# A change to a kernel

A Trainium2 kernel in raw Bass. Each change is traced through the code before it is run; then its result is given, and at the end why.

## The inputs

From the reference program:

~~~python
D_MODEL = 1024
BATCH = 1
SEQ = 2048
DEPTH = 1
DEC_BATCH = 1
DEC_SEQ = 32
PAST_LEN = 4096
CHUNK = 64
Q_BLOCK = 2 * CHUNK
HEAD_DIM = 64
D_R = D_MODEL // 2
D_F = D_MODEL - D_R
D_MIX = D_R + D_F
RWKV_HEADS = D_R // HEAD_DIM
FOX_HEADS = D_F // HEAD_DIM
DECAY_LORA = 64
A_LORA = 64
G_LORA = 128
RWKV_COLS = 3 * D_R + DECAY_LORA + A_LORA + G_LORA
FOX_COLS = 3 * D_F + FOX_HEADS + D_F
IN_COLS = RWKV_COLS + FOX_COLS
SHIFT = 2
N_EXPERTS = 32
N_GROUPS = 4
EXPERTS_PER_GROUP = N_EXPERTS // N_GROUPS
TOP_K = 2
D_EXPERT = D_MODEL // 2
MOE_BLOCK = 128
ALPHA = (2 * DEPTH) ** 0.25
BETA = (8 * DEPTH) ** -0.25
FORGET_BIAS = 3.0
LN_EPS = 1e-5
GN_EPS = 64e-5
QK_EPS = 1e-6
SCALE = HEAD_DIM ** -0.5
kernel_name = 'hybrid_rwkv7_fox_grouped_moe_stream_step'
~~~

The reference program's inputs, by name, type and shape:

~~~text
x_prompt: float32 [1, 2048, 1024]
x_sample: float32 [1, 32, 1024]
cache_fox_k: float32 [1, 1, 4096, 8, 64]
cache_fox_v: float32 [1, 1, 4096, 8, 64]
cache_fox_logf: float32 [1, 1, 4096, 8]
state_rwkv: float32 [1, 1, 8, 64, 64]
state_rwkv_shift: float32 [1, 1, 1, 1792]
w_in: float32 [1, 1024, 3848]
rwkv_mu: float32 [1, 1792]
rwkv_w0: float32 [1, 512]
rwkv_w2: float32 [1, 64, 512]
rwkv_a0: float32 [1, 512]
rwkv_a2: float32 [1, 64, 512]
rwkv_g2: float32 [1, 128, 512]
rwkv_k_k: float32 [1, 512]
rwkv_k_a: float32 [1, 512]
rwkv_r_k: float32 [1, 8, 64]
rwkv_lnx_w: float32 [1, 512]
rwkv_lnx_b: float32 [1, 512]
fox_b_f: float32 [1, 8]
fox_q_g: float32 [1, 64]
fox_k_g: float32 [1, 64]
w_out: float32 [1, 1024, 1024]
ln1_g: float32 [1, 1024]
ln1_b: float32 [1, 1024]
ln2_g: float32 [1, 1024]
ln2_b: float32 [1, 1024]
router_w: float32 [1024, 32]
router_b: float32 [32]
moe_w1: float32 [1, 32, 1024, 512]
moe_w3: float32 [1, 32, 1024, 512]
moe_w2: float32 [1, 32, 512, 1024]
~~~

## The kernel

This version passes the check below. Parts that the changes do not touch are left out, as marked.

~~~python
from contextlib import ExitStack
import concourse.bass as bass
from concourse import mybir
F32 = mybir.dt.float32
I32 = mybir.dt.int32
U32 = mybir.dt.uint32
ALU = mybir.AluOpType
ACT = mybir.ActivationFunctionType
AX_X = mybir.AxisListType.X
P = 128
D = 1024
KD = D // P
SEQ = 2048
NEW = 32
PAST = 4096
NT = SEQ // P
TILES = NT + 1
ROWS = TILES * P
HEADS = 8
DH = 64
DG = HEADS * DH
# ... lines 22 to 26 left out
EXPERTS = 32
GROUPS = 4
PER_GROUP = EXPERTS // GROUPS
DE = D // 2
TOKENS = SEQ + NEW
HALF_ROWS = P // 2
HALF_BLOCKS = (2 * TOKENS + EXPERTS * (HALF_ROWS - 1)) // HALF_ROWS
BLOCKS = HALF_BLOCKS // 2
ALPHA = 2.0 ** 0.25
LN_EPS = 1e-5
GN_EPS = 64e-5
QK_EPS = 1e-6
# ... lines 39 to 44 stand in the diff
        assert len(set(names)) == len(names)
    def begin(self, eng):
        eng.nop().then_inc(self.sem, self.ahead * len(self.names))
    def done(self, name):
        assert self.names[self.at % len(self.names)] == name, (self.names[self.at % len(self.names)], name)
        self.at += 1
        return self.sem, 1
    def after(self, name, t):
        return self.sem, (t + self.ahead) * len(self.names) + self.names.index(name) + 1
def hold(eng, sem):
    eng.sem_inc(sem, 1)
def begin_stores(eng, stored, per_tile=16):
# ... lines 57 to 60 left out
        for slot in (0, 1):
            tile(2 * j + slot, slot, j)
    tile(NT, 0, NT // 2, **last)
def constants(nc, ctx):
    keep = {}
    def sb(name, shape, dt=F32):
        keep[name] = ctx.enter_context(nc.sbuf_tensor(name, shape, dt))
        return keep[name]
    ready = ctx.enter_context(nc.semaphore("constants_ready"))
    keep["constants_ready"] = ready
    ident, ones, upto, before, after = (sb(n, [P, P]) for n in ("ident", "ones", "upto", "before", "after"))
    halves, causal = sb("halves", [P, P]), sb("causal", [P, P])
    sb("expert_id", [P, EXPERTS])
    sb("group_of", [P, EXPERTS])
    sb("expert", [P, TILES, 2])
    sb("logits", [P, TILES, EXPERTS])
    sb("gate", [P, TILES, 2])
    sb("rank", [P, TILES, 2])
    sb("counts", [P, EXPERTS])
    sb("row", [P, TILES, 2], I32)
    sb("frame_of", [P, BLOCKS], I32)
# ... lines 82 to 109 left out
            step(pool.tensor_copy(keep["expert_id"][:, :], ids[:, 0, :]))
            step(pool.tensor_copy(keep["group_of"][:, :], ids[:, 1, :]))
# ... lines 112 to 118 left out
def fox_projection(nc, io, keep):
    with ExitStack() as ctx:
        def sb(name, shape, dt=F32):
            return ctx.enter_context(nc.sbuf_tensor(name, shape, dt))
        def sem(name):
            return ctx.enter_context(nc.semaphore(name))
        psum = [ctx.enter_context(nc.psum_tensor(f"fp{b}", [P, 512], F32)) for b in range(8)]
        X, Q, K, V, G, S, T = psum[0:2], psum[2], psum[3], psum[4], psum[5], psum[6], psum[7]
# ... lines 127 to 129 left out
        bf = sb("f_bf", [P, HEADS])
# ... lines 131 to 161 left out
        block = ctx.enter_context(nc.Block())
# ... lines 163 to 206 left out
        def _(pool):
            pool.wait_ge(*xpe.after("xT1", NT - 2))
            pool.memset(x[:, 0, :], 0.0).then_inc(pool_ready, 1)
# ... lines 210 to 356 left out
        def sb(name, shape, dt=F32):
            return ctx.enter_context(nc.sbuf_tensor(name, shape, dt))
        def sem(name):
            semaphores.append(nc.alloc_semaphore(name=name))
            return semaphores[-1]
        PA, PB, CA, CB = (ctx.enter_context(nc.psum_tensor(f"rp_{n}", [P, 2, 512], F32)) for n in ("pa", "pb", "ca", "cb"))
        w = keep["w_rwkv"]
        w2 = sb("r_w2", [P, DG])
# ... lines 365 to 398 left out
        earlier = sb("r_earlier", [P, 2, C])
# ... lines 400 to 409 left out
        pool_held, held, pe_held = sem("r_pool_held"), sem("r_held"), sem("r_pe_held")
# ... lines 411 to 453 left out
        def eight(tile, at=0):
# ... lines 455 to 461 left out
        def over(ap, n=P):
            return ap.unsqueeze(2).broadcast_to([P, ap.shape[1], n])
        CROSSED = [(e, (e + turn) % 2, p) for turn in (0, 1) for p in range(PAIRS) for e in (0, 1)]
        block = ctx.enter_context(nc.Block())
# ... lines 466 to 561 left out
            def tile(t, slot, j, first=False, following=True):
                if isinstance(t, int) and t == NT - 2:
                    eng.wait_ge(*pre.after("xT1", NT - 2))
                    eng.memset(x[:, 0, :], 0.0).then_inc(pad_zeroed, 1)
                if following:
                    prepare(t + 1, 1 - slot, j + slot)
# ... lines 568 to 998 left out
            eng.tensor_tensor(eye[:, :], keep["ident"][:, 0:C], keep["ident"][:, C:P], ALU.add).then_inc(eye_made, 1)
            for c in (0, 1):
                h = half_of(c)
                eng.tensor_copy(earlier[h, 0, :], keep["before"][h, h])
                eng.tensor_copy(earlier[h, 1, :], keep["upto"][h, h])
                eng.tensor_copy(later[h, :], keep["after"][h, h])
# ... lines 1005 to 1045 left out
                    ins = eng.tensor_tensor_scan(out=cum[:, p, 1:P + 1], data0=keep["ones"][:, :], data1=ld[:, p, :],
                                                 initial=0.0, op0=ALU.mult, op1=ALU.add)
# ... lines 1048 to 1098 left out
                def row(m, n=C):
                    return m.unsqueeze(1).broadcast_to([P, HEADS, n])
# ... lines 1101 to 1239 left out
        def sb(name, shape, dt=F32):
            return ctx.enter_context(nc.sbuf_tensor(name, shape, dt))
        def sem(name):
            return ctx.enter_context(nc.semaphore(name))
# ... lines 1244 to 1250 left out
        score = [[ctx.enter_context(nc.psum_tensor(f"a_score{c}{e}", [P, 512], F32)) for e in (0, 1)] for c in (0, 1)]
        turned = [ctx.enter_context(nc.psum_tensor(f"a_turned{b}", [P, 512], F32)) for b in range(3)]
# ... lines 1253 to 1262 left out
        total = sb("a_total", [P, 4, 2, 4])
# ... lines 1264 to 1271 left out
        scored = sem("a_scored")
# ... lines 1273 to 1326 left out
        steps = list(schedule())
# ... lines 1328 to 1370 left out
        block = ctx.enter_context(nc.Block())
# ... lines 1372 to 1589 left out
        def sb(name, shape, dt=F32):
            return ctx.enter_context(nc.sbuf_tensor(name, shape, dt))
        def sem(name):
            return ctx.enter_context(nc.semaphore(name))
        turned = [ctx.enter_context(nc.psum_tensor(f"c_turned{a}", [P, 512], F32)) for a in range(PAIRS)]
        score = [[ctx.enter_context(nc.psum_tensor(f"c_score{s}{g}", [P, 512], F32)) for g in (0, 1)] for s in (0, 1)]
# ... lines 1596 to 1599 left out
        pick = sb("c_pick", [HEADS, 2, P])
# ... lines 1601 to 1609 left out
        total = sb("c_total", [P, 2, 4])
# ... lines 1611 to 1627 left out
        scored = sem("c_scored")
# ... lines 1629 to 1639 left out
        block = ctx.enter_context(nc.Block())
# ... lines 1641 to 1865 left out
def normalise(eng, dve, held, act_after, z, stats, mv, std, t):
    for half in (0, 1):
        ins = eng.bn_stats(stats[:, half, :], z[:, half * 512:(half + 1) * 512])
    ins.then_inc(*dve.done("stats"))
# ... lines 1870 to 1875 left out
    eng.reciprocal(mv[:, 3:4], std).then_inc(*dve.done("rstd"))
    eng.wait_ge(*dve.after("rstd", t))
    eng.tensor_scalar(z, z, mv[:, 0:1], mv[:, 3:4], ALU.subtract, ALU.mult).then_inc(*dve.done("norm"))
def mix(nc, io, keep):
    with ExitStack() as ctx:
        def sb(name, shape, dt=F32):
            return ctx.enter_context(nc.sbuf_tensor(name, shape, dt))
        def sem(name):
            return ctx.enter_context(nc.semaphore(name))
# ... lines 1885 to 1887 left out
        SC = ctx.enter_context(nc.psum_tensor("m_SC", [P, 512], F32))
# ... lines 1889 to 1896 left out
        z = sb("m_z", [P, D])
# ... lines 1898 to 1904 stand in the diff
        held = sem("m_held")
# ... lines 1906 to 1908 left out
        pe = Steps(sem("m_pe_steps"), ["hT0", "hT1", "score"])
        act = Steps(sem("m_act_steps"), ["std", "hT0", "hT1", "score"])
        dve = Steps(sem("m_dve_steps"), ["z0", "z1", "stats", "mv", "eps", "rstd", "norm", "gain", "out"])
# ... lines 1912 to 1921 stand in the diff
            begin_stores(sp, stored)
            def loads(t, slot, x_src, rows=P):
                sp.dma_start(ry[:, slot, :, :], io["ryT"][:, :, bass.ds(t * P, P)].rearrange("a p t -> p a t"))\
                  .then_inc(loaded[slot], 16)
                sp.dma_start(og[:, slot, :], io["og"][bass.ds(t * P, P), :]).then_inc(loaded[slot], 16)
                sp.dma_start(x[0:rows, slot, :], x_src).then_inc(loaded[slot], 16)
            def store(t, slot):
                sp.wait_ge(*dve.after("out", t))
                sp.dma_start(io["h"][bass.ds(t * P, P), :], h[:, slot, :]).then_inc(stored[slot], 16)
            loads(0, 0, io["x_prompt"][0, 0:P, :])
# ... lines 1932 to 1937 stand in the diff
                for slot in (0, 1):
# ... lines 1939 to 1950 left out
        def _(eng):
# ... lines 1952 to 1957 stand in the diff
        def _(eng):
            mpe.begin(eng)
            pe.begin(eng)
            ident = keep["ident"][:, :]
            def product(t, slot, turn):
# ... lines 1963 to 1979 left out
            def tile(t, slot, j):
                eng.wait_ge(*dve.after("out", t))
                for half in (0, 1):
                    eng.wait_ge(*act.after(f"hT{half}", t - 1))
                    for k in range(4):
                        c = 4 * half + k
                        mm = eng.transpose(HT[half][:, k * P:(k + 1) * P], h[:, slot, c * P:(c + 1) * P], ident)
# ... lines 1987 to 1995 stand in the diff
        @block.scalar
        def _(eng):
            mact.begin(eng)
            act.begin(eng)
            def product(t, slot, turn):
                eng.wait_ge(*mpe.after("fT", t))
                eng.wait_ge(*mpe.after("m", t - 1))
                eng.copy(fT[:, :, :], FT[:, :].rearrange("p (a t) -> p a t", a=PAIRS)).then_inc(*mact.done("fT"))
            def tile(t, slot, j):
                eng.wait_ge(*dve.after("eps", t))
                eng.activation(std[:, :], mv[:, 2:3], ACT.Sqrt).then_inc(*act.done("std"))
                for half in (0, 1):
                    eng.wait_ge(*pe.after(f"hT{half}", t))
                    eng.wait_ge(*pe.after("score", t - 1))
# ... lines 2010 to 2019 stand in the diff
            def product(t, slot, turn):
                eng.wait_ge(loaded[slot], 48 * (turn + 1))
                eng.wait_ge(*mpe.after("fT", t - 1))
                eng.tensor_tensor(f[:, :].unsqueeze(1), keep["fy"][:, bass.ds(t, 1), :], og[:, slot, :].unsqueeze(1),
                                  ALU.mult).then_inc(*mdve.done("f"))
            def tile(t, slot, j):
# ... lines 2026 to 2034 left out
                normalise(eng, dve, held, act.after("std", t), z[:, :], stats, mv, std[:, :], t)
                eng.wait_ge(*dve.after("norm", t))
# ... lines 2037 to 2148 stand in the diff
            return ctx.enter_context(nc.sbuf_tensor(name, shape, dt))
        def sem(name):
            return ctx.enter_context(nc.semaphore(name))
        frames = ctx.enter_context(nc.psum_tensor("d_frames", [P, 512], F32))
        ci = sb("d_ci", [P, EXPERTS], I32)
        nb = sb("d_nb", [P, EXPERTS])
        end, first = sb("d_end", [P, EXPERTS]), sb("d_first", [P, EXPERTS])
        N2 = 2 * TILES
        eq = sb("d_eq", [P, N2, EXPERTS])
        base = sb("d_base", [P, N2])
# ... lines 2159 to 2171 stand in the diff
            n = [0]
            def at(ins):
# ... lines 2174 to 2185 stand in the diff
            at(eng.tensor_tensor(eq[:, :, :], eq[:, :, :], first[:, :].unsqueeze(1).broadcast_to([P, N2, EXPERTS]),
                                 ALU.mult))
            at(eng.tensor_reduce(base[:, :], eq[:, :, :], AX_X, ALU.add))
            row = keep["row"][:, :, :].rearrange("p n i -> p (n i)")
# ... lines 2190 to 2196 left out
            for i, by in ((0, -float(BLOCKS)), (1, float(HALF_ROWS))):
                at(eng.scalar_tensor_tensor(out=partf[:, i, :], in0=second[:, :], scalar=by, in1=partf[:, i, :],
# ... lines 2199 to 2241 stand in the diff
            return ctx.enter_context(nc.sbuf_tensor(name, shape, dt))
        def sem(name):
            return ctx.enter_context(nc.semaphore(name))
        KE = DE // P
        XT = [ctx.enter_context(nc.psum_tensor(f"e_XT{b}", [P, 512], F32)) for b in range(2)]
        H1 = ctx.enter_context(nc.psum_tensor("e_H1", [P, 512], F32))
# ... lines 2248 to 2256 stand in the diff
        xT = sb("e_xT", [P, 2, KD, P])
        a = sb("e_a", [P, DE])
# ... lines 2259 to 2271 stand in the diff
        pe = Steps(sem("e_pe_steps"), ["h1", "h3"])
        act = Steps(sem("e_act_steps"), ["a"])
# ... lines 2274 to 2277 left out
        block = ctx.enter_context(nc.Block())
# ... lines 2279 to 2284 left out
        def over_blocks_ahead(eng, body, rest):
# ... lines 2286 to 2292 left out
            rest(BLOCKS - 1, 1, PAIRED - 1)
        def before(s, j):
# ... lines 2295 to 2315 stand in the diff
                    second_row(b + 1, "w1")
# ... lines 2317 to 2322 left out
            def ahead(b, s):
# ... lines 2324 to 2335 stand in the diff
                    ahead(2 * j + s + 2, s)
# ... lines 2337 to 2339 left out
        def _(eng):
            pool.begin(eng)
            def body(b, s, j):
                eng.wait_ge(*xpe.after("xT1", b - 2))
                hold(eng, held)
                eng.tensor_copy(idx[:, s:s + 1], keep["frame_of"][:, bass.ds(b, 1)]).then_inc(*pool.done("idx"))
                eng.wait_ge(*pool.after("idx", b))
                hold(eng, held)
                eng.indirect_dma_start(out=x[:, s, :], out_offset=None, in_=io["h"][:, :],
                                       in_offset=bass.IndirectOffsetOnAxis(ap=idx[:, s:s + 1], axis=0),
                                       bounds_check=ROWS - 1, oob_is_err=False).then_inc(x_loaded[s], 16)
            over_blocks(eng, body)
        @block.tensor
        def _(eng):
# ... lines 2354 to 2356 left out
            ident = keep["ident"][:, :]
# ... lines 2358 to 2366 left out
            def loaded(name, b, s, j):
                eng.wait_ge(first_loaded[name][s], 16 * (j + 1))
                eng.wait_ge(second_loaded[name], 16 * (b + 1))
            def product(name, b, s, j, place):
                w, out = {"h1": (w1, H1), "h3": (w3, H3)}[name]
                for k in range(KD):
                    on, off = k == 0, k == KD - 1
                    eng.matmul(out[lower, :], xT[:, s, k, lower], w[:, SECOND, k, :], start=on, stop=off)
                    mm = eng.matmul(out[upper, :], xT[:, s, k, upper], w[:, bass.ds(place, 1), k, :], start=on, stop=off)
                mm.then_inc(*pe.done(name))
# ... lines 2377 to 2475 left out
def combine(nc, io, keep):
    with ExitStack() as ctx:
        def sb(name, shape, dt=F32):
            return ctx.enter_context(nc.sbuf_tensor(name, shape, dt))
        def sem(name):
            return ctx.enter_context(nc.semaphore(name))
# ... lines 2482 to 2500 left out
        done = Steps(sem("z_done_steps"), ["gain", "out"])
        block = ctx.enter_context(nc.Block())
# ... lines 2503 to 2597 left out
        def _(eng):
            dve.begin(eng)
            done.begin(eng)
            eng.tensor_scalar(scaled[:, :], keep["ident"][:, :], ALPHA, None, ALU.mult).then_inc(scaled_made, 1)
# ... lines 2602 to 2610 left out
            for t in range(TILES):
                s, _ = turn(t)
                eng.wait_ge(*pe.after("sum", t))
                for half in (0, 1):
                    ins = eng.bn_stats(stats[:, s, half, :], Z[s][:, half * HALF:(half + 1) * HALF])
# ... lines 2616 to 2625 left out
def build(nc, io):
    with ExitStack() as ctx:
        keep = constants(nc, ctx)
        for name in ("w_rwkv", "w_out", "sample", "early_keys"):
            keep[name + "_loaded"] = ctx.enter_context(nc.semaphore(name + "_loaded"))
# ... lines 2631 to 2634 left out
        with ExitStack() as inner:
# ... lines 2636 to 2638 left out
            for name, shape in (("c_q", [P, PAIRS, NEW]), ("c_knew", [P, PAIRS, NEW]), ("c_negc", [HEADS, NEW]),
                                ("c_lf", [P, PAST // P, HEADS])):
                keep[name] = inner.enter_context(nc.sbuf_tensor(name, shape, F32))
# ... lines 2642 to 2650 stand in the diff
        'rwkv_lnx_w', 'rwkv_lnx_b', 'fox_b_f', 'fox_q_g', 'fox_k_g', 'w_out', 'ln1_g', 'ln1_b', 'ln2_g', 'ln2_b',
# ... lines 2652 to 2667 left out
    arrays, io = {}, {}
# ... lines 2669 to 2671 left out
        io[name] = nc.dram_tensor(f"in_{name}", a.shape, mybir.dt.from_np(a.dtype), kind="ExternalInput").ap()
    for name, shape, _ in _OUTS:
        io[name] = nc.dram_tensor(f"out_{name}", shape, F32, kind="ExternalOutput").ap()
    for name, shape, dt in _SCRATCH:
        io[name] = nc.dram_tensor(f"scratch_{name}", shape, dt, kind="Internal").ap()
# ... lines 2677 to 2679 left out
~~~

## The check

Each version is built for the chip and then run in the instruction-level simulator with its race detector on. The run must end, and the outputs must be finite and agree with the reference within bounds. A version can fail by a data race, a semaphore race, a deadlock, NaN or inf, wrong values, a read of memory that it has not written, or a refusal by the build. The simulator fills memory that was never written with NaN and refuses most reads of bytes that still belong to an earlier tile.

## Change 1, to the kernel above

~~~diff
--- before.py
+++ after.py
@@ -39,6 +39,7 @@
 SCALE = DH ** -0.5
 DECAY = 0.6065306597126334
 FAR = -1e30
+SECOND = 2
 class Steps:
     def __init__(self, sem, names, ahead=1):
         self.sem, self.names, self.ahead, self.at = sem, names, ahead, 0
@@ -1898,7 +1899,22 @@
         stats, mv, std = sb("m_stats", [P, 2, 6]), sb("m_mv", [P, 4]), sb("m_std", [P, 1])
         h = sb("m_h", [P, 2, D])
         hT = sb("m_hT", [P, KD, P])
+        rb = sb("t_rb", [P, EXPERTS])
+        score, sel, selm, gm, both, rank, base = (sb("t_" + n, [P, TILES, EXPERTS]) for n in (
+            "score", "sel", "selm", "gm", "both", "rank", "base"))
+        top = sb("t_top", [P, TILES, GROUPS, 8])
+        gs, gbest, ebest = (sb("t_" + n, [P, TILES, 8]) for n in ("gs", "gbest", "ebest"))
+        gidx, eidx = sb("t_gidx", [P, TILES, 8], U32), sb("t_eidx", [P, TILES, 8], U32)
+        gid, gsum, ginv = (sb("t_" + n, [P, TILES]) for n in ("gid", "gsum", "ginv"))
+        pick = sb("t_pick", [P, TILES, 2, EXPERTS])
+        prod = sb("t_prod", [P, TILES, 2, EXPERTS])
+        graw = sb("t_graw", [P, TILES, 2])
+        ROUTED = [(0, 4), (4, 8), (8, 12), (12, 15), (15, TILES)]
+        BEFORE, TOTAL = 4 * EXPERTS, 8 * EXPERTS
+        assert all(hi - lo <= 4 for lo, hi in ROUTED)
         weights_loaded = sem("m_weights_loaded")
+        bias_loaded, scored, padded, ranked = sem("t_bias_loaded"), sem("t_scored"), sem("t_padded"), sem("t_ranked")
+        steps, chosen, based, picked, counted = (sem("t_" + n) for n in ("steps", "chosen", "based", "picked", "counted"))
         loaded = [sem(f"m_loaded{s}") for s in (0, 1)]
         stored = [sem(f"m_stored{s}") for s in (0, 1)]
         rest_zeroed, rows_padded = sem("m_rest_zeroed"), sem("m_rows_padded")
@@ -1912,10 +1928,9 @@
         block = ctx.enter_context(nc.Block())
         def ahead_over_tiles(eng, product, tile):
             product(0, 0, 0)
-            with eng.Fori(0, NT // 2) as j:
-                for slot in (0, 1):
-                    product(2 * j + slot + 1, 1 - slot, j + slot)
-                    tile(2 * j + slot, slot, j)
+            for t in range(NT):
+                product(t + 1, (t + 1) % 2, (t + 1) // 2)
+                tile(t, t % 2, t // 2)
             tile(NT, 0, NT // 2)
         @block.sync
         def _(sp):
@@ -1932,6 +1947,7 @@
             loads(1, 1, io["x_prompt"][0, P:2 * P, :])
             with nc.allow_non_contiguous_dma(reason="small rows for all partitions"):
                 sp.dma_start(rw[:, :, :], io["router_w"].rearrange("(c p) n -> p c n", p=P)).then_inc(weights_loaded, 16)
+                sp.dma_start(rb[:, :], io["router_b"].unsqueeze(0).broadcast_to([P, EXPERTS])).then_inc(bias_loaded, 16)
                 sp.dma_start(gain[:, :], io["ln1_g"].broadcast_to([P, D])).then_inc(weights_loaded, 16)
                 sp.dma_start(offset[:, :], io["ln1_b"].broadcast_to([P, D])).then_inc(weights_loaded, 16)
             with sp.Fori(0, NT // 2 - 1) as j:
@@ -1952,6 +1968,8 @@
             eng.memset(keep["fy"][NEW:2 * NEW, NT, :], 0.0).then_inc(rest_zeroed, 1)
             eng.memset(keep["fy"][DH:P, NT, :], 0.0).then_inc(rest_zeroed, 1)
             eng.wait_ge(rest_zeroed, 2)
+            eng.memset(gs[:, :, :], FAR).then_inc(padded, 1)
+            eng.wait_ge(padded, 1)
             eng.wait_ge(*dve.after("z1", NT - 2))
             eng.memset(x[:, 0, :], 0.0).then_inc(rows_padded, 1)
         @block.tensor
@@ -1987,9 +2005,27 @@
                     mm.then_inc(*pe.done(f"hT{half}"))
                 eng.wait_ge(*act.after("hT1", t))
                 eng.wait_ge(*act.after("score", t - 1))
+                for n, (lo, hi) in enumerate(ROUTED):
+                    if t == hi + 2:
+                        eng.wait_ge(counted, n + 1)
                 for c in range(KD):
                     mm = eng.matmul(SC[:, 0:EXPERTS], hT[:, c, :], rw[:, c, :], start=(c == 0), stop=(c == KD - 1))
                 mm.then_inc(*pe.done("score"))
+                for n, (lo, hi) in enumerate(ROUTED):
+                    if t == min(hi + 1, NT):
+                        ranks(n, lo, hi)
+            def ranks(n, lo, hi):
+                eng.wait_ge(picked, n + 1)
+                eng.wait_ge(*act.after("score", min(hi + 1, NT)))
+                if n:
+                    eng.wait_ge(counted, n)
+                for rows, a, z in ((P, lo, min(hi, NT)), (NEW, max(lo, NT), hi)):
+                    if a < z:
+                        at, m = (a - lo) * EXPERTS, (z - a) * EXPERTS
+                        rhs = both[0:rows, a:z, :].rearrange("p t e -> p (t e)")
+                        eng.matmul(SC[:, BEFORE + at:BEFORE + at + m], keep["before"][0:rows, :], rhs, start=True, stop=True)
+                        mm = eng.matmul(SC[:, TOTAL + at:TOTAL + at + m], keep["ones"][0:rows, :], rhs, start=True, stop=True)
+                mm.then_inc(ranked, 1)
             eng.wait_ge(keep["w_out_loaded"], 16)
             eng.wait_ge(weights_loaded, 48)
             ahead_over_tiles(eng, product, tile)
@@ -2010,10 +2046,89 @@
                     eng.copy(hT[:, 4 * half:4 * half + 4, :], HT[half][:, :].rearrange("p (a t) -> p a t", a=4))\
                        .then_inc(*act.done(f"hT{half}"))
                 eng.wait_ge(*pe.after("score", t))
-                eng.copy(keep["logits"][:, bass.ds(t, 1), :], SC[:, 0:EXPERTS].unsqueeze(1)).then_inc(*act.done("score"))
+                eng.copy(keep["logits"][:, t, :], SC[:, 0:EXPERTS]).then_inc(*act.done("score"))
+                for lo, hi in ROUTED:
+                    if t == hi - 1:
+                        eng.wait_ge(*act.after("score", t))
+                        eng.activation(score[:, lo:hi, :], keep["logits"][:, lo:hi, :], ACT.Sigmoid).then_inc(scored, 1)
             ahead_over_tiles(eng, product, tile)
         @block.vector
         def _(eng):
+            count_of = [0]
+            def at(ins):
+                count_of[0] += 1
+                ins.then_inc(steps, 1)
+                eng.wait_ge(steps, count_of[0])
+            def choose(n, lo, hi):
+                m = hi - lo
+                def over(ap, rest):
+                    return ap.unsqueeze(2).broadcast_to([P, m, rest])
+                def row(ap):
+                    return ap.unsqueeze(1).broadcast_to([P, m, EXPERTS])
+                def maxima(done, values, best, index):
+                    for t in range(lo, hi):
+                        eng.max(out=best[:, t, :], in_=values[:, t, :]).then_inc(chosen, 1)
+                    eng.wait_ge(chosen, done + m)
+                    for t in range(lo, hi):
+                        eng.max_index(out=index[:, t, :], in_max=best[:, t, :], in_values=values[:, t, :])\
+                           .then_inc(chosen, 1)
+                    eng.wait_ge(chosen, done + 2 * m)
+                g = slice(lo, hi)
+                eng.wait_ge(scored, n + 1)
+                if n == 0:
+                    eng.wait_ge(bias_loaded, 16)
+                    eng.wait_ge(padded, 1)
+                at(eng.tensor_tensor(sel[:, g, :], score[:, g, :], row(rb[:, :]), ALU.add))
+                for t in range(lo, hi):
+                    for k in range(GROUPS):
+                        ins = eng.max(out=top[:, t, k, :], in_=sel[:, t, k * PER_GROUP:(k + 1) * PER_GROUP])
+                    ins.then_inc(chosen, 1)
+                eng.wait_ge(chosen, 5 * lo + m)
+                at(eng.tensor_tensor(gs[:, g, 0:GROUPS].unsqueeze(3), top[:, g, :, 0:1], top[:, g, :, 1:2], ALU.add))
+                maxima(5 * lo + m, gs, gbest, gidx)
+                at(eng.tensor_copy(gid[:, g], gidx[:, g, 0:1].rearrange("p t o -> p (t o)")))
+                at(eng.tensor_tensor(gm[:, g, :], row(keep["group_of"][:, :]), over(gid[:, g], EXPERTS), ALU.is_equal))
+                at(eng.tensor_scalar(selm[:, g, :], gm[:, g, :], -FAR, FAR, ALU.mult, ALU.add))
+                at(eng.tensor_tensor(gm[:, g, :], gm[:, g, :], sel[:, g, :], ALU.mult))
+                at(eng.tensor_tensor(selm[:, g, :], selm[:, g, :], gm[:, g, :], ALU.add))
+                maxima(5 * lo + 3 * m, selm, ebest, eidx)
+                at(eng.tensor_copy(keep["expert"][:, g, :], eidx[:, g, 0:2]))
+                for i in (0, 1):
+                    at(eng.tensor_tensor(pick[:, g, i, :], row(keep["expert_id"][:, :]),
+                                         keep["expert"][:, g, i:i + 1].broadcast_to([P, m, EXPERTS]), ALU.is_equal))
+                eng.tensor_tensor(both[:, g, :], pick[:, g, 0, :], pick[:, g, 1, :], ALU.add).then_inc(picked, 1)
+                for i in (0, 1):
+                    at(eng.tensor_tensor(prod[:, g, i, :], pick[:, g, i, :], score[:, g, :], ALU.mult))
+                at(eng.tensor_reduce(graw[:, g, :], prod[:, g, :, :], AX_X, ALU.add))
+                at(eng.tensor_tensor(gsum[:, g].unsqueeze(2), graw[:, g, 0:1], graw[:, g, 1:2], ALU.add))
+                at(eng.reciprocal(ginv[:, g], gsum[:, g]))
+                at(eng.tensor_tensor(keep["gate"][:, g, :], graw[:, g, :], over(ginv[:, g], 2), ALU.mult))
+            def count(n, lo, hi):
+                g, m = slice(lo, hi), (hi - lo) * EXPERTS
+                eng.wait_ge(ranked, n + 1)
+                eng.wait_ge(*act.after("score", min(hi + 1, NT)))
+                for t in range(lo, hi):
+                    eng.wait_ge(based, t + 1)
+                    before_t = SC[:, TOTAL + (t - lo) * EXPERTS:TOTAL + (t - lo + 1) * EXPERTS]
+                    after_t = base[:, t + 1, :] if t < NT else keep["counts"][:, :]
+                    eng.tensor_tensor(after_t, base[:, t, :], before_t, ALU.add).then_inc(based, 1)
+                eng.wait_ge(based, hi + 1)
+                eng.tensor_tensor(rank[:, g, :].rearrange("p t e -> p (t e)"), SC[:, BEFORE:BEFORE + m],
+                                  base[:, g, :].rearrange("p t e -> p (t e)"), ALU.add).then_inc(counted, 1)
+                eng.wait_ge(counted, n + 1)
+                for i in (0, 1):
+                    at(eng.tensor_tensor(prod[:, g, i, :], pick[:, g, i, :], rank[:, g, :], ALU.mult))
+                at(eng.tensor_reduce(keep["rank"][:, g, :], prod[:, g, :, :], AX_X, ALU.add))
+            def route_behind(t):
+                for n, (lo, hi) in enumerate(ROUTED):
+                    if hi < TILES and t == hi + 1:
+                        count(n, lo, hi)
+                for n, (lo, hi) in enumerate(ROUTED):
+                    if t == min(hi, NT):
+                        choose(n, lo, hi)
+                if t == NT:
+                    count(len(ROUTED) - 1, *ROUTED[-1])
+            eng.memset(base[:, 0, :], 0.0).then_inc(based, 1)
             mdve.begin(eng)
             dve.begin(eng)
             eng.wait_ge(rest_zeroed, 2)
@@ -2037,112 +2152,28 @@
                 eng.tensor_tensor(z[:, :], z[:, :], gain[:, :], ALU.mult).then_inc(*dve.done("gain"))
                 eng.wait_ge(*dve.after("gain", t))
                 eng.tensor_tensor(h[:, slot, :], z[:, :], offset[:, :], ALU.add).then_inc(*dve.done("out"))
+                route_behind(t)
             eng.wait_ge(weights_loaded, 48)
             ahead_over_tiles(eng, product, tile)
-def route(nc, io, keep):
-    with ExitStack() as ctx:
-        def sb(name, shape, dt=F32):
-            return ctx.enter_context(nc.sbuf_tensor(name, shape, dt))
-        def sem(name):
-            return ctx.enter_context(nc.semaphore(name))
-        before = [ctx.enter_context(nc.psum_tensor(f"t_before{s}", [P, 512], F32)) for s in (0, 1)]
-        total = [ctx.enter_context(nc.psum_tensor(f"t_total{s}", [P, 512], F32)) for s in (0, 1)]
-        rb = sb("t_rb", [P, EXPERTS])
-        score, sel, selm, gm, both, rank, base = (sb("t_" + n, [P, TILES, EXPERTS]) for n in (
-            "score", "sel", "selm", "gm", "both", "rank", "base"))
-        top = sb("t_top", [P, TILES, GROUPS, 8])
-        gs, gbest, ebest = (sb("t_" + n, [P, TILES, 8]) for n in ("gs", "gbest", "ebest"))
-        gidx, eidx = sb("t_gidx", [P, TILES, 8], U32), sb("t_eidx", [P, TILES, 8], U32)
-        gid, gsum, ginv = (sb("t_" + n, [P, TILES]) for n in ("gid", "gsum", "ginv"))
-        pick = sb("t_pick", [P, TILES, 2, EXPERTS])
-        prod = sb("t_prod", [P, TILES, 2, EXPERTS])
-        graw = sb("t_graw", [P, TILES, 2])
-        bias_loaded, scored, padded, ranked = sem("t_bias_loaded"), sem("t_scored"), sem("t_padded"), sem("t_ranked")
-        steps = sem("t_steps")
-        chosen = sem("t_chosen")
-        counted = sem("t_counted")
-        picked = sem("t_picked")
-        block = ctx.enter_context(nc.Block())
-        @block.sync
-        def _(sp):
-            with nc.allow_non_contiguous_dma(reason="one row for all partitions"):
-                sp.dma_start(rb[:, :], io["router_b"].unsqueeze(0).broadcast_to([P, EXPERTS])).then_inc(bias_loaded, 16)
-        @block.gpsimd
-        def _(eng):
-            eng.memset(gs[:, :, :], FAR).then_inc(padded, 1)
-        @block.scalar
-        def _(eng):
-            eng.activation(score[:, :, :], keep["logits"][:, :, :], ACT.Sigmoid).then_inc(scored, 1)
-        @block.tensor
-        def _(eng):
-            eng.wait_ge(picked, 1)
-            cols = NT * EXPERTS
-            for s, (rows, tiles) in enumerate(((P, slice(0, NT)), (NEW, slice(NT, TILES)))):
-                n = (tiles.stop - tiles.start) * EXPERTS
-                rhs = both[0:rows, tiles, :].rearrange("p t e -> p (t e)")
-                eng.matmul(before[s][:, 0:n], keep["before"][0:rows, :], rhs, start=True, stop=True)
-                eng.matmul(total[s][:, 0:n], keep["ones"][0:rows, :], rhs, start=True, stop=True).then_inc(ranked, 1)
-        @block.vector
-        def _(eng):
-            n = [0]
-            def at(ins):
-                n[0] += 1
-                ins.then_inc(steps, 1)
-                eng.wait_ge(steps, n[0])
-            def over(ap, rest):
-                return ap.unsqueeze(2).broadcast_to([P, TILES, rest])
-            def row(ap):
-                return ap.unsqueeze(1).broadcast_to([P, TILES, EXPERTS])
-            def maxima(done, values, best, index):
-                for t in range(TILES):
-                    eng.max(out=best[:, t, :], in_=values[:, t, :]).then_inc(chosen, 1)
-                eng.wait_ge(chosen, done + TILES)
-                for t in range(TILES):
-                    eng.max_index(out=index[:, t, :], in_max=best[:, t, :], in_values=values[:, t, :])\
-                       .then_inc(chosen, 1)
-                eng.wait_ge(chosen, done + 2 * TILES)
-            eng.wait_ge(scored, 1)
-            eng.wait_ge(bias_loaded, 16)
-            at(eng.tensor_tensor(sel[:, :, :], score[:, :, :], row(rb[:, :]), ALU.add))
-            for t in range(TILES):
-                for g in range(GROUPS):
-                    ins = eng.max(out=top[:, t, g, :], in_=sel[:, t, g * PER_GROUP:(g + 1) * PER_GROUP])
-                ins.then_inc(chosen, 1)
-            eng.wait_ge(chosen, TILES)
-            eng.wait_ge(padded, 1)
-            at(eng.tensor_tensor(gs[:, :, 0:GROUPS].unsqueeze(3), top[:, :, :, 0:1], top[:, :, :, 1:2], ALU.add))
-            maxima(TILES, gs, gbest, gidx)
-            at(eng.tensor_copy(gid[:, :], gidx[:, :, 0:1].rearrange("p t o -> p (t o)")))
-            at(eng.tensor_tensor(gm[:, :, :], row(keep["group_of"][:, :]), over(gid[:, :], EXPERTS), ALU.is_equal))
-            at(eng.tensor_scalar(selm[:, :, :], gm[:, :, :], -FAR, FAR, ALU.mult, ALU.add))
-            at(eng.tensor_tensor(gm[:, :, :], gm[:, :, :], sel[:, :, :], ALU.mult))
-            at(eng.tensor_tensor(selm[:, :, :], selm[:, :, :], gm[:, :, :], ALU.add))
-            maxima(3 * TILES, selm, ebest, eidx)
-            at(eng.tensor_copy(keep["expert"][:, :, :], eidx[:, :, 0:2]))
-            for i in (0, 1):
-                at(eng.tensor_tensor(pick[:, :, i, :], row(keep["expert_id"][:, :]),
-                                     keep["expert"][:, :, i:i + 1].broadcast_to([P, TILES, EXPERTS]), ALU.is_equal))
-            eng.tensor_tensor(both[:, :, :], pick[:, :, 0, :], pick[:, :, 1, :], ALU.add).then_inc(picked, 1)
-            for i in (0, 1):
-                at(eng.tensor_tensor(prod[:, :, i, :], pick[:, :, i, :], score[:, :, :], ALU.mult))
-            at(eng.tensor_reduce(graw[:, :, :], prod[:, :, :, :], AX_X, ALU.add))
-            at(eng.tensor_tensor(gsum[:, :].unsqueeze(2), graw[:, :, 0:1], graw[:, :, 1:2], ALU.add))
-            at(eng.reciprocal(ginv[:, :], gsum[:, :]))
-            at(eng.tensor_tensor(keep["gate"][:, :, :], graw[:, :, :], over(ginv[:, :], 2), ALU.mult))
-            eng.wait_ge(ranked, 2)
-            eng.memset(base[:, 0, :], 0.0).then_inc(counted, 1)
-            for t in range(NT):
-                eng.wait_ge(counted, t + 1)
-                eng.tensor_tensor(base[:, t + 1, :], base[:, t, :], total[0][:, t * EXPERTS:(t + 1) * EXPERTS],
-                                  ALU.add).then_inc(counted, 1)
-            eng.wait_ge(counted, TILES)
-            at(eng.tensor_tensor(keep["counts"][:, :], base[:, NT, :], total[1][:, 0:EXPERTS], ALU.add))
-            at(eng.tensor_tensor(rank[:, 0:NT, :].rearrange("p t e -> p (t e)"), before[0][:, :],
-                                 base[:, 0:NT, :].rearrange("p t e -> p (t e)"), ALU.add))
-            at(eng.tensor_tensor(rank[:, NT, :], before[1][:, 0:EXPERTS], base[:, NT, :], ALU.add))
-            for i in (0, 1):
-                at(eng.tensor_tensor(prod[:, :, i, :], pick[:, :, i, :], rank[:, :, :], ALU.mult))
-            at(eng.tensor_reduce(keep["rank"][:, :, :], prod[:, :, :, :], AX_X, ALU.add))
+def expert_loads(sp, io, keep):
+    tiles_of, held = keep["e_weights"], keep["e_sp_held"]
+    first_loaded, second_loaded = keep["e_first_loaded"], keep["e_second_loaded"]
+    def weights(name, e):
+        return io["moe_" + name][0, bass.ds(e, 1)].rearrange("o (p k) n -> p o k n", p=P)
+    def first_row(b, s, *names):
+        e = sp.value_load(keep["block_expert"][0:1, bass.ds(b, 1)], min_val=0, max_val=EXPERTS - 1)
+        place = sp.value_load(keep["block_place"][0:1, bass.ds(b, 1)], min_val=0, max_val=1)
+        fresh = sp.value_load(keep["block_fresh"][0:1, bass.ds(b, 1)], min_val=0, max_val=1)
+        for name in names:
+            sp.dma_start(tiles_of[name][:, bass.ds(place, 1), :, :], weights(name, e), cond=fresh)\
+              .then_inc(first_loaded[name][s], 16)
+    def second_row(b, name):
+        hold(sp, held)
+        e = sp.value_load(keep["block_expert"][0:1, bass.ds(b + BLOCKS, 1)], min_val=0, max_val=EXPERTS - 1)
+        fresh = sp.value_load(keep["block_fresh"][0:1, bass.ds(b + BLOCKS, 1)], min_val=0, max_val=1)
+        sp.dma_start(tiles_of[name][:, SECOND:SECOND + 1, :, :], weights(name, e), cond=fresh)\
+          .then_inc(second_loaded[name], 16)
+    return first_row, second_row
 def dispatch(nc, io, keep):
     with ExitStack() as ctx:
         def sb(name, shape, dt=F32):
@@ -2159,13 +2190,20 @@
         part = sb("d_part", [P, 2, N2], I32)
         partf = sb("d_partf", [P, 2, N2])
         second = sb("d_second", [P, N2])
-        cmp = sb("d_cmp", [1, HALF_BLOCKS, EXPERTS])
+        col_i, col, be_col = sb("d_col_i", [P, 1], I32), sb("d_col", [P, 1]), sb("d_be_col", [P, 1])
+        cmp = sb("d_cmp", [P, EXPERTS])
         be, bf, fresh = (sb("d_" + n, [1, HALF_BLOCKS]) for n in ("be", "bf", "fresh"))
+        turned = sb("d_turned", [BLOCKS, P])
+        blocks_row = ctx.enter_context(nc.psum_tensor("d_blocks_row", [P, 512], F32))
+        frames_back = ctx.enter_context(nc.psum_tensor("d_frames_back", [P, 512], F32))
         count_i, count = sb("d_count_i", [P, P], I32), sb("d_count", [P, P])
         frame_i, frame = sb("d_frame_i", [P, N2], I32), sb("d_frame", [P, N2])
         in_block = sb("d_in_block", [P, N2, BLOCKS])
         in_row = sb("d_in_row", [P, N2, P])
         numbered, steps, marked, placed = sem("d_numbered"), sem("d_steps"), sem("d_marked"), sem("d_placed")
+        ends_known, blocks_turned, blocks_known = sem("d_ends_known"), sem("d_blocks_turned"), sem("d_blocks_known")
+        frames_copied, frames_turned = sem("d_frames_copied"), sem("d_frames_turned")
+        PIECES = [(0, 9), (9, 18), (18, 27), (27, N2)]
         block = ctx.enter_context(nc.Block())
         @block.vector
         def _(eng):
@@ -2174,12 +2212,31 @@
                 n[0] += 1
                 ins.then_inc(steps, 1)
                 eng.wait_ge(steps, n[0])
+            eng.wait_ge(numbered, 3)
+            at(eng.tensor_copy(count[:, :], count_i[:, :]))
+            at(eng.tensor_copy(frame[:, :], frame_i[:, :]))
+            at(eng.tensor_copy(col[:, :], col_i[:, :]))
             at(eng.tensor_scalar(ci[:, :], keep["counts"][:, :], float(HALF_ROWS - 1), None, ALU.add))
             at(eng.tensor_scalar(ci[:, :], ci[:, :], 6, None, ALU.arith_shift_right))
             at(eng.tensor_copy(nb[:, :], ci[:, :]))
             at(eng.tensor_tensor_scan(out=end[:, :], data0=keep["ones"][:, 0:EXPERTS], data1=nb[:, :], initial=0.0,
                                       op0=ALU.mult, op1=ALU.add))
+            at(eng.tensor_tensor(cmp[:, :], end[:, :], col[:, :].broadcast_to([P, EXPERTS]), ALU.is_le))
+            at(eng.tensor_reduce(be_col[:, :], cmp[:, :], AX_X, ALU.add))
+            eng.tensor_scalar(be_col[:, :], be_col[:, :], float(EXPERTS - 1), None, ALU.min).then_inc(ends_known, 1)
             at(eng.tensor_tensor(first[:, :], end[:, :], nb[:, :], ALU.subtract))
+            eng.wait_ge(blocks_turned, 1)
+            at(eng.tensor_copy(be[:, :], blocks_row[0:1, 0:HALF_BLOCKS]))
+            at(eng.tensor_copy(keep["block_expert"][:, :], be[:, :]))
+            at(eng.tensor_tensor(fresh[:, 1:HALF_BLOCKS], be[:, 1:HALF_BLOCKS], be[:, 0:HALF_BLOCKS - 1], ALU.not_equal))
+            for i in (0, BLOCKS):
+                at(eng.memset(fresh[:, i:i + 1], 1.0))
+            at(eng.tensor_copy(keep["block_fresh"][:, :], fresh[:, :]))
+            at(eng.tensor_tensor_scan(out=bf[:, :], data0=keep["ones"][0:1, 0:HALF_BLOCKS], data1=fresh[:, :], initial=0.0,
+                                      op0=ALU.mult, op1=ALU.add))
+            at(eng.tensor_copy(keep["block_place"][:, :], bf[:, :]))
+            eng.tensor_scalar(keep["block_place"][:, :], keep["block_place"][:, :], 1, None, ALU.bitwise_and)\
+               .then_inc(blocks_known, 1)
             at(eng.tensor_tensor(eq[:, :, :], keep["expert_id"][:, :].unsqueeze(1).broadcast_to([P, N2, EXPERTS]),
                                  keep["expert"][:, :, :].rearrange("p n i -> p (n i)").unsqueeze(2)
                                  .broadcast_to([P, N2, EXPERTS]), ALU.is_equal))
@@ -2199,43 +2256,48 @@
                                             op0=ALU.mult, op1=ALU.add))
             at(eng.scalar_tensor_tensor(out=row, in0=partf[:, 0, :], scalar=float(P), in1=partf[:, 1, :],
                                         op0=ALU.mult, op1=ALU.add))
-            eng.wait_ge(numbered, 2)
-            at(eng.tensor_copy(count[:, :], count_i[:, :]))
-            at(eng.tensor_copy(frame[:, :], frame_i[:, :]))
-            at(eng.tensor_tensor(in_row[:, :, :], count[:, :].unsqueeze(1).broadcast_to([P, N2, P]),
-                                 partf[:, 1, :].unsqueeze(2).broadcast_to([P, N2, P]), ALU.is_equal))
             at(eng.tensor_tensor(in_block[:, :, :], count[:, 0:BLOCKS].unsqueeze(1).broadcast_to([P, N2, BLOCKS]),
                                  partf[:, 0, :].unsqueeze(2).broadcast_to([P, N2, BLOCKS]), ALU.is_equal))
-            eng.tensor_tensor(in_block[:, :, :], in_block[:, :, :], frame[:, :].unsqueeze(2)
-                              .broadcast_to([P, N2, BLOCKS]), ALU.mult).then_inc(marked, 1)
-            at(eng.tensor_tensor(cmp[:, :, :], end[0:1, :].unsqueeze(1).broadcast_to([1, HALF_BLOCKS, EXPERTS]),
-                                 count[0:1, 0:HALF_BLOCKS].unsqueeze(2).broadcast_to([1, HALF_BLOCKS, EXPERTS]), ALU.is_le))
-            at(eng.tensor_reduce(be[:, :], cmp[:, :, :], AX_X, ALU.add))
-            at(eng.tensor_scalar(be[:, :], be[:, :], float(EXPERTS - 1), None, ALU.min))
-            at(eng.tensor_copy(keep["block_expert"][:, :], be[:, :]))
-            at(eng.tensor_tensor(fresh[:, 1:HALF_BLOCKS], be[:, 1:HALF_BLOCKS], be[:, 0:HALF_BLOCKS - 1], ALU.not_equal))
-            for i in (0, BLOCKS):
-                at(eng.memset(fresh[:, i:i + 1], 1.0))
-            at(eng.tensor_copy(keep["block_fresh"][:, :], fresh[:, :]))
-            at(eng.tensor_tensor_scan(out=bf[:, :], data0=keep["ones"][0:1, 0:HALF_BLOCKS], data1=fresh[:, :], initial=0.0,
-                                      op0=ALU.mult, op1=ALU.add))
-            at(eng.tensor_copy(keep["block_place"][:, :], bf[:, :]))
-            at(eng.tensor_scalar(keep["block_place"][:, :], keep["block_place"][:, :], 1, None, ALU.bitwise_and))
+            at(eng.tensor_tensor(in_block[:, :, :], in_block[:, :, :], frame[:, :].unsqueeze(2)
+                                 .broadcast_to([P, N2, BLOCKS]), ALU.mult))
+            for a, b in PIECES:
+                eng.tensor_tensor(in_row[:, a:b, :], count[:, :].unsqueeze(1).broadcast_to([P, b - a, P]),
+                                  partf[:, 1, a:b].unsqueeze(2).broadcast_to([P, b - a, P]), ALU.is_equal).then_inc(marked, 1)
             eng.wait_ge(placed, 1)
-            at(eng.tensor_copy(keep["frame_of"][:, :], frames[:, 0:BLOCKS]))
+            eng.tensor_copy(turned[:, :], frames[0:BLOCKS, 0:P]).then_inc(frames_copied, 1)
+            eng.wait_ge(frames_turned, 1)
+            at(eng.tensor_copy(keep["frame_of"][:, :], frames_back[:, 0:BLOCKS]))
+        @block.sync
+        def _(sp):
+            first_row, second_row = expert_loads(sp, io, keep)
+            sp.wait_ge(blocks_known, 1)
+            hold(sp, keep["e_sp_held"])
+            first_row(0, 0, "w1")
+            second_row(0, "w1")
+            first_row(0, 0, "w3")
+            second_row(0, "w3")
+            first_row(1, 1, "w1", "w3")
+            first_row(0, 0, "w2")
         @block.tensor
         def _(eng):
-            eng.wait_ge(marked, 1)
-            for n in range(N2):
-                rows = P if n < 2 * NT else NEW
-                mm = eng.matmul(frames[:, 0:BLOCKS], in_row[0:rows, n, :], in_block[0:rows, n, :],
-                                start=(n == 0), stop=(n == N2 - 1))
+            eng.wait_ge(ends_known, 1)
+            eng.matmul(blocks_row[0:1, 0:P], be_col[:, :], keep["ident"][:, :], start=True, stop=True).then_inc(blocks_turned, 1)
+            for n, (a, b) in enumerate(PIECES):
+                eng.wait_ge(marked, n + 1)
+                for m in range(a, b):
+                    rows = P if m < 2 * NT else NEW
+                    mm = eng.matmul(frames[0:BLOCKS, 0:P], in_block[0:rows, m, :], in_row[0:rows, m, :],
+                                    start=(m == 0), stop=(m == N2 - 1))
             mm.then_inc(placed, 1)
+            eng.wait_ge(frames_copied, 1)
+            eng.transpose(frames_back[:, 0:BLOCKS], turned[:, :], keep["ident"][0:BLOCKS, 0:BLOCKS]).then_inc(frames_turned, 1)
         @block.gpsimd
         def _(eng):
             eng.iota(count_i[:, :], pattern=[[1, P]], base=0, channel_multiplier=0).then_inc(numbered, 1)
             eng.wait_ge(numbered, 1)
             eng.iota(frame_i[:, :], pattern=[[P, TILES], [0, 2]], base=0, channel_multiplier=1).then_inc(numbered, 1)
+            eng.wait_ge(numbered, 2)
+            eng.iota(col_i[:, :], pattern=[[0, 1]], base=0, channel_multiplier=1).then_inc(numbered, 1)
 def experts(nc, io, keep):
     with ExitStack() as ctx:
         def sb(name, shape, dt=F32):
@@ -2248,9 +2310,7 @@
         H3 = ctx.enter_context(nc.psum_tensor("e_H3", [P, 512], F32))
         GT = ctx.enter_context(nc.psum_tensor("e_GT", [P, 512], F32))
         Y = [ctx.enter_context(nc.psum_tensor(f"e_Y{b}", [P, 512], F32)) for b in range(2)]
-        w1, w3 = sb("e_w1", [P, 3, KD, DE]), sb("e_w3", [P, 3, KD, DE])
-        w2 = sb("e_w2", [P, 3, KE, D])
-        SECOND = 2
+        w1, w3, w2 = (keep["e_weights"][n] for n in ("w1", "w3", "w2"))
         upper, lower = slice(0, HALF_ROWS), slice(HALF_ROWS, P)
         idx = sb("e_idx", [P, 2], I32)
         x = sb("e_x", [P, 2, D])
@@ -2259,13 +2319,11 @@
         g = sb("e_g", [P, DE])
         gT = sb("e_gT", [P, KE, P])
         y = sb("e_y", [P, 2, D])
-        first_loaded = {n: [sem(f"e_{n}_first_loaded{s}") for s in (0, 1)] for n in ("w1", "w3", "w2")}
-        second_loaded = {n: sem(f"e_{n}_second_loaded") for n in ("w1", "w3", "w2")}
-        tiles_of = {"w1": w1, "w3": w3, "w2": w2}
+        first_loaded, second_loaded = keep["e_first_loaded"], keep["e_second_loaded"]
         pool = Steps(sem("e_pool_steps"), ["idx"])
         x_loaded = [sem(f"e_x_loaded{s}") for s in (0, 1)]
         stored = [sem(f"e_stored{s}") for s in (0, 1)]
-        held, sp_held = sem("e_pool_held"), sem("e_sp_held")
+        held, sp_held = sem("e_pool_held"), keep["e_sp_held"]
         xpe = Steps(sem("e_x_pe_steps"), ["xT0", "xT1"], ahead=2)
         xact = Steps(sem("e_x_act_steps"), ["xT0"])
         xdve = Steps(sem("e_x_dve_steps"), ["xT1"])
@@ -2295,21 +2353,7 @@
             return (1 - s, j - 1 + s)
         @block.sync
         def _(sp):
-            def weights(name, e):
-                return io["moe_" + name][0, bass.ds(e, 1)].rearrange("o (p k) n -> p o k n", p=P)
-            def first_row(b, s, *names):
-                e = sp.value_load(keep["block_expert"][0:1, bass.ds(b, 1)], min_val=0, max_val=EXPERTS - 1)
-                place = sp.value_load(keep["block_place"][0:1, bass.ds(b, 1)], min_val=0, max_val=1)
-                fresh = sp.value_load(keep["block_fresh"][0:1, bass.ds(b, 1)], min_val=0, max_val=1)
-                for name in names:
-                    sp.dma_start(tiles_of[name][:, bass.ds(place, 1), :, :], weights(name, e), cond=fresh)\
-                      .then_inc(first_loaded[name][s], 16)
-            def second_row(b, name):
-                hold(sp, sp_held)
-                e = sp.value_load(keep["block_expert"][0:1, bass.ds(b + BLOCKS, 1)], min_val=0, max_val=EXPERTS - 1)
-                fresh = sp.value_load(keep["block_fresh"][0:1, bass.ds(b + BLOCKS, 1)], min_val=0, max_val=1)
-                sp.dma_start(tiles_of[name][:, SECOND:SECOND + 1, :, :], weights(name, e), cond=fresh)\
-                  .then_inc(second_loaded[name], 16)
+            first_row, second_row = expert_loads(sp, io, keep)
             def body(b, s, last=False):
                 if not last:
                     sp.wait_ge(*pe.after("h1", b))
@@ -2324,12 +2368,6 @@
                 sp.wait_ge(*pe.after("h3", b - 2))
                 hold(sp, sp_held)
                 first_row(b, s, "w1", "w3")
-            first_row(0, 0, "w1")
-            second_row(0, "w1")
-            first_row(0, 0, "w3")
-            second_row(0, "w3")
-            first_row(1, 1, "w1", "w3")
-            first_row(0, 0, "w2")
             with sp.Fori(0, PAIRED - 1) as j:
                 for s in (0, 1):
                     body(2 * j + s, s)
@@ -2642,9 +2680,15 @@
             fox_prompt(nc, io, keep)
             fox_sample(nc, io, keep)
             mix(nc, io, keep)
-        route(nc, io, keep)
-        dispatch(nc, io, keep)
-        experts(nc, io, keep)
+        with ExitStack() as inner:
+            keep["e_weights"] = {name: inner.enter_context(nc.sbuf_tensor(f"e_{name}", shape, F32))
+                                 for name, shape in (("w1", [P, 3, KD, DE]), ("w3", [P, 3, KD, DE]), ("w2", [P, 3, DE // P, D]))}
+            keep["e_first_loaded"] = {n: [inner.enter_context(nc.semaphore(f"e_{n}_first_loaded{s}")) for s in (0, 1)]
+                                      for n in ("w1", "w3", "w2")}
+            keep["e_second_loaded"] = {n: inner.enter_context(nc.semaphore(f"e_{n}_second_loaded")) for n in ("w1", "w3", "w2")}
+            keep["e_sp_held"] = inner.enter_context(nc.semaphore("e_sp_held"))
+            dispatch(nc, io, keep)
+            experts(nc, io, keep)
         combine(nc, io, keep)
 _INS = ['x_prompt', 'x_sample', 'cache_fox_k', 'cache_fox_v', 'cache_fox_logf', 'state_rwkv', 'state_rwkv_shift',
         'w_in', 'rwkv_mu', 'rwkv_w0', 'rwkv_w2', 'rwkv_a0', 'rwkv_a2', 'rwkv_g2', 'rwkv_k_k', 'rwkv_k_a', 'rwkv_r_k',
~~~

### Trace

1. Hunks in order.
- `SECOND = 2` becomes global.
- `mix` gains the routing tiles, `ROUTED`, `BEFORE = 128`, `TOTAL = 256` and nine semaphores; its tile loop is unrolled.
- SP loads `rb` (`bias_loaded`); GpSimd fills `gs` (`padded`).
- TensorE: a `counted` wait before the score matmul; `ranks` writes `SC` columns 128 to 383.
- ScalarE: sigmoid per group (`scored`).
- VectorE: `choose`, `count`, `route_behind`; `route` is removed; `expert_loads` is new.
- `dispatch`: `col`, `be_col`, `turned`, banks `blocks_row` and `frames_back`, swapped matmul operands, a transpose, the first weight loads.
- `experts`, `build`: weights and their semaphores move to `keep`.

2. Schedule, NT = 16, TILES = 17, groups (0,4), (4,8), (8,12), (12,15), (15,17).
- Sigmoid at t = hi-1: 3, 7, 11, 14, 16.
- `choose` at min(hi,16): 4, 8, 12, 15, 16.
- `ranks` at min(hi+1,16): 5, 9, 13, 16 (n=3, then n=4).
- `count` at hi+1: 5, 9, 13, 16; the last group after `choose(4)` at 16.
- TensorE `counted` wait at hi+2: 6, 10, 14; 17 and 19 never occur.

3. Is there a cycle at t = 5? VectorE has issued product(6) and out(5), then `count(0)` waits `ranked >= 1`. TensorE tile(5) needs out(5) and hT1(5), then `ranks(0)` needs `picked >= 1` (tile 4) and score copy 5. TensorE product(6) precedes tile(5) and needs f(6), issued by VectorE before tile(5). ScalarE tile(5) needs eps(5), which precedes `count`. The middle of TensorE `product` is left out. TensorE tile(6) waits `counted >= 1`, given in VectorE tile 5. `choose(0)` at t = 4 needs ScalarE tile 3 only.
At t = 16: `count(3)` needs `ranks(3)`, which needs `picked >= 4` (t = 15) and copy 16. `choose(4)` needs `scored >= 5` from ScalarE tile 16. `ranks(4)` needs `picked >= 5` and `counted >= 4`, both issued before `count(4)`. Every printed wait is met.

4. `SC` is one bank. The Trainium skill, "PSUM — Partial Sum Buffer", states that two engines on one bank and quadrant collide even on disjoint columns, reads included. Group 0:
- score matmul 5, then copy 5 (`pe.after("score", t)`), then `ranks(0)` (`act.after("score", min(hi + 1, NT))`), then `count(0)` (`ranked`, same copy).
- Score matmul 6 waits `counted >= 1`, raised on the `rank` add. The `base` adds that read `SC` end earlier, by `wait_ge(based, hi + 1)`. Copy 6 follows matmul 6.
- After `counted`, `count` reads `pick`, `rank`, `prod` in SBUF only.
Group 3: no score matmul or copy follows tile 16. `ranks(4)` waits `counted >= 4` before overwriting columns 128 to 191 and 256 to 319.
Each `ranks` matmul has `start=True, stop=True`, and the score group is closed before it, so clearing the bank's bits hits no open group. Columns read: four tiles give 128..255 and 256..383; group 3 reads 96 columns as written; group 4 writes at 0 (128 rows) and 32 (32 rows) and reads 64.

5. Counts. `chosen` gains 5 per tile: group (4,8) starts at 20, waits 24, 28, 32, then `5*lo + 3*m` = 32 gives 36, 40. Group (15,17) starts at 75, ends at 85. Each wait names the full count issued. `based`: memset gives 1; tile t waits t+1, leaves t+2; after t = hi-1 it is hi+1. At t = 16 the sum goes to `counts`, and 18 is reached. `picked`, `scored`, `ranked`, `counted` gain one per group from one engine each. `weights_loaded` keeps three DMAs, 48, since `rb` has its own semaphore.

6. Neighbours on VectorE. `both` reads `pick`, written under `at`. The following `prod` write reads `pick` and `score` only. `count` rewrites `prod[:, g]` after the `graw` reduce was waited on by `at`. `both[:, g]` is written once and read after `picked`. `gs` columns 4..7 come from the memset, waited at n = 0. The sigmoid waits on its engine's own copy t = hi-1; earlier copies were each waited on by the next score matmul, which this copy follows. `base[:, 0]` is read after `based >= 1`. The GpSimd memset of `gs` is closed by `padded` before the `x` memset. The waits lost with `route` all reappear, those on `bias_loaded` and `padded` at n = 0, the others per group.

7. Dispatch values. HALF_BLOCKS = (4160 + 2016) // 64 = 96, BLOCKS = 48, N2 = 34. `col` holds p; `cmp` = (end <= p), summed and clamped to 31, is the old `be` laid along partitions. `counts` is written on all 128 partitions by the `ones` matmul, so `end` is whole. The matmul has lhsT `be_col` [128,1], rhs `ident` [128,128], out [1,128]; 96 columns are read. `frames[0:48, 0:128]` = in_blockᵀ·in_row is the transpose of the old product; `turned` [48,128] with a 48×48 identity gives [128,48].

8. Dispatch order. `numbered >= 3` precedes the three casts; the iotas are chained. The `min` on `be_col` signals `ends_known`; the next instruction touches `end`, `nb`, `first`. `blocks_row`, `frames`, `frames_back` are three banks, each handed over by `blocks_turned`, `placed`, `frames_copied`, `frames_turned`. The frames matmuls read `in_block`, finished under `at` before the first `marked`. The four `marked` increments come from one engine without waits between; the skill page above gives VectorE's queue as strict FIFO, and the pieces are disjoint: 0..8, 9..17, 18..26, 27..33. `blocks_known` rides on the last write of `block_place`; `block_expert` and `block_fresh` were waited on earlier. SP waits on it, then calls `hold` before the `value_load`s.

9. Can the weight DMAs hit live bytes? They stay in flight past the end of `dispatch`. `e_weights` is allocated before the dispatch tiles and lives through `experts`, so no overlap. TensorE waits `first_loaded[name][s] >= 16*(j+1)` and `second_loaded >= 16*(b+1)`; the moved calls give the same increments on the same semaphores. The first loop load into w1's second row waits `pe.after("h1", b)`. What a block's end does with DMAs in flight is not in the printed lines.

10. Space in `dispatch`, bytes per partition: weights 3 × 49152 = 147456; `in_row` 17408, `in_block` 6528, `eq` 4352, `count` pair 1024, `turned` 512, `be`/`bf`/`fresh` 1152, about 1.7 KiB more: near 180 KB. Constants: seven [P,P] 3584, `logits` 2176, about 2 KB more. That is about 188 KB against about 208 KiB, by the Trainium skill, "SBUF — State Buffer". Lines 2631 to 2634 are left out. `mix` grows by 7×2176 + 2176 + 5×544 + 2×4352 + about 500 = about 29 KB; its total cannot be formed. PSUM in `mix` does not grow.

11. No printed line yields a fault. The riskiest new access is VectorE's read of `SC` in `count` between score matmuls, closed by `eng.wait_ge(counted, n + 1)` at t = hi+2 and by the `act.after("score", min(hi + 1, NT))` waits. The remaining risk lies in SBUF space in `mix` and in the DMAs crossing the block boundary. The version should pass.

Verdict before the run: it passes the check (chance of passing: 72 in 100).

### Result

The version passed the check. It also gave the right result on a Trainium2 chip.

## Why change 1 passed

A near version failed with a data race:

~~~text
PsumBankConflict: PSUM bank conflict (core 0): Activation READ(m_SC) and the earlier PE WRITE(m_SC) both use PSUM bank 7, partitions 0-31, and nothing orders them: the earlier instruction is PE instruction #13189 and engine Activation is only synchronized with PE instructions through #13187.
Prior Instruction I-24436 :  PE Matmult out=[dt.float32@m_SC_set+256:[[512, 128], [1, 128]]] in=[dt.float32@t_both_set:[[544, 128], [1, 128]], dt.float32@ones_set:[[128, 128], [1, 128]]] start_tensor_calc=True stop_tensor_calc=True tile_size=(128, 128) tile_position=(0, 0)  update:S[t_ranked]++1
[cut]
~~~

From that version to this one:

~~~diff
--- before.py
+++ after.py
@@ -2017,4 +2017,5 @@
             def ranks(n, lo, hi):
                 eng.wait_ge(picked, n + 1)
+                eng.wait_ge(*act.after("score", min(hi + 1, NT)))
                 if n:
                     eng.wait_ge(counted, n)
~~~

The change puts the rank matmuls into `m_SC`, the bank that ScalarE reads for the logits. The rule comes from the Trainium skill, "PSUM — Partial Sum Buffer": two engines on one bank and quadrant must be ordered even when their columns are disjoint. Here ScalarE reads `SC[:, 0:EXPERTS]`, and `ranks` writes from column 128 up.

In TensorE's `tile`, `ranks` follows the score matmul of tile min(hi + 1, NT). ScalarE's copy of that tile waits only for `pe.after("score", t)`, so it is free to run beside the rank matmuls. The line `eng.wait_ge(*act.after("score", min(hi + 1, NT)))` in `ranks` holds them until the copy has finished. The next copy, where a tile follows, comes after the next score matmul, which waits on `counted`.

The near version lacks that line. Its message names the matmul into `m_SC_set+256` from `t_both_set` and `ones_set`, 128 columns wide, which updates `t_ranked`: the `TOTAL` matmul of a four-tile group. ScalarE is synchronized through #13187 only, two instructions before #13189. That fits the last score matmul followed by the two rank matmuls, and the reader is the copy into `keep["logits"]`, the one ScalarE instruction in `mix` that reads `SC`. In the kernel before the change, `route` used banks of its own. The near version was not run on a chip.

The trace in hindsight. Step 4 decided it: it applied the bank rule to `SC` and placed `ranks` behind the logits copy through `act.after("score", min(hi + 1, NT))`, the line the near version lacks. One word of step 3 is false: `choose(0)` does not need ScalarE tile 3 only, since it also waits on `bias_loaded` and `padded`. Neither depends on the tile loop, so no cycle follows. 

Step 3 rested on the left-out middle of TensorE's `product`, step 9 on unprinted block-end behaviour, and step 10 on left-out allocations. The build and run settle these three doubts: the printed and unprinted waits are met, `mix` and `dispatch` fit in SBUF, and the weight DMAs that cross from `dispatch` into `experts` raised no race. The chip run also gave the right result.

To carry over. When a change packs new matmul outputs into free columns of a PSUM bank that ScalarE or VectorE already reads, list the bank's accesses in order and find a completion wait in both directions at each hand-over between engines. On one bank and quadrant, the matmul after a signalled one needs a wait that covers the reader that the signal released.
